# A change to a kernel

A Trainium2 kernel in raw Bass. Each change is traced through the code before it is run; then its result is given, and at the end why.

## The inputs

From the reference program:

~~~python
D_MODEL = 1024
BATCH = 1
SEQ = 256
DEPTH = 2
GRID_W = 64
N_BRANCH = 4
BRANCH_W = 256
HEAD_DIM = 64
ATT_HEADS = 4
ATT_KV_HEADS = 2
ATT_BLOCK = 128
ROPE_THETA = 10000.0
QK_EPS = 1e-6
RW_HEADS = 4
RW_DECAY_LORA = 64
RW_A_LORA = 64
RW_G_LORA = 128
RW_GN_EPS = 64e-5
RW_SIZES = (BRANCH_W, BRANCH_W, BRANCH_W, RW_DECAY_LORA, RW_DECAY_LORA, RW_A_LORA, RW_G_LORA)
RW_COLS = sum(RW_SIZES)
S5_GROUP = 16
S5_GROUPS = BRANCH_W // S5_GROUP
S5_STATE = 64
ML_HEADS = 4
ML_CHUNK = 64
ML_CONV_W = 5
IN_SIZES = (ATT_HEADS * HEAD_DIM, ATT_KV_HEADS * HEAD_DIM, ATT_KV_HEADS * HEAD_DIM, RW_COLS, BRANCH_W,
            2 * BRANCH_W, BRANCH_W, 2 * ML_HEADS, 2 * ML_HEADS, BRANCH_W)
IN_COLS = sum(IN_SIZES)
D_FF = 2816
N_EXPERTS = 8
TOP_K = 2
D_FF_EXPERT = 3584
N_DENSE = (DEPTH + 1) // 2
N_MOE = DEPTH // 2
ALPHA = (2 * DEPTH) ** 0.25
BETA = (8 * DEPTH) ** -0.25
LN_EPS = 1e-5
kernel_name = 'hybrid_gated_parallel_encoder'
~~~

The reference program's inputs, by name, type and shape:

~~~text
x: float32 [1, 256, 1024]
w_in: float32 [2, 1024, 2896]
b_in: float32 [2, 2896]
att_gq: float32 [2, 64]
att_gk: float32 [2, 64]
rw_mix: float32 [2, 2, 1088]
rw_w0: float32 [2, 2, 256]
rw_w2: float32 [2, 2, 64, 256]
rw_a0: float32 [2, 256]
rw_a2: float32 [2, 64, 256]
rw_g2: float32 [2, 128, 256]
rw_kk: float32 [2, 256]
rw_ka: float32 [2, 256]
rw_rk: float32 [2, 4, 64]
rw_ln_g: float32 [2, 256]
rw_ln_b: float32 [2, 256]
s5_lam_re: float32 [2, 2, 16, 64]
s5_lam_im: float32 [2, 2, 16, 64]
s5_log_dt: float32 [2, 2, 16]
s5_b_re: float32 [2, 16, 64, 16]
s5_b_im: float32 [2, 16, 64, 16]
s5_c_re: float32 [2, 2, 16, 16, 64]
s5_c_im: float32 [2, 2, 16, 16, 64]
s5_d: float32 [2, 256]
s5_glu_w: float32 [2, 256, 256]
s5_glu_b: float32 [2, 256]
ml_conv_w: float32 [2, 5, 512]
ml_conv_b: float32 [2, 512]
ml_ib: float32 [2, 2, 4]
ml_fb: float32 [2, 2, 4]
w_gate: float32 [2, 4, 1024, 1024]
b_gate: float32 [2, 4, 1024]
w_branch: float32 [2, 4, 256, 1024]
w_out: float32 [2, 1024, 1024]
ln1_g: float32 [2, 1024]
ln1_b: float32 [2, 1024]
ffn_w1: float32 [1, 1024, 2816]
ffn_w3: float32 [1, 1024, 2816]
ffn_w2: float32 [1, 2816, 1024]
moe_router: float32 [1, 1024, 8]
moe_w1: float32 [1, 8, 1024, 3584]
moe_w3: float32 [1, 8, 1024, 3584]
moe_w2: float32 [1, 8, 3584, 1024]
ln2_g: float32 [2, 1024]
ln2_b: float32 [2, 1024]
~~~

## The kernel

This version passes the check below. Parts that the changes do not touch are left out, as marked.

~~~python
from contextlib import ExitStack
import numpy as np
import concourse.bass as bass
from concourse import mybir
from concourse.alu_op_type import AluOpType as ALU
F32 = mybir.dt.float32
I32 = mybir.dt.int32
U32 = mybir.dt.uint32
ACT = mybir.ActivationFunctionType
AX = mybir.AxisListType.X
P = 128
T = 256
TT = T // P
D = 1024
# ... lines 15 to 18 left out
HD = 64
CH = 64
NCH = T // CH
# ... lines 22 to 26 left out
CAP = 88
# ... lines 28 to 62 left out
def constants():
# ... lines 64 to 86 left out
    j, i = (p % CH)[:, None], np.arange(CH)[None, :]
    put("cmask", np.concatenate([j < i, j <= i, j > i, j >= i], 1))
    lm = []
    for d in range(2):
        for lev in range(6):
            s = 1 << lev
# ... lines 93 to 96 left out
    put("reset", np.broadcast_to((t % CH != 0), (P, T)))
# ... lines 98 to 114 left out
def encoder(nc, A):
    with ExitStack() as ctx:
# ... lines 117 to 120 left out
        banks = [ctx.enter_context(nc.psum_tensor(f"bank{i}", [P, 512], F32)) for i in range(8)]
        RB = 6
        ring = sb("ring", [P, RING, UNIT])
        x_tok = sb("x_tok", [P, TT, D])
# ... lines 125 to 156 left out
        ident = C("ident")
        EPS6, EPSG, EPSL, HALFPI = (C("eps", k, 1) for k in range(4))
        S = {n: sem(n) for n in (
            "bank_filled", "act_freed", "dve_freed", "act_step", "dve_step", "pool_step", "x_loaded", "ident_loaded", "cst_loaded", "pv_loaded", "pm_loaded", "pv2_loaded", "pm2_loaded",
            "lnp_loaded", "ln_cols_loaded", "xT_ready", "xT_ready_dve", "p_ready", "pads_zeroed", "unit_used", "stored",
            "at_qg", "at_sq", "at_rs", "at_qr", "at_v", "at_max", "at_exp", "at_p", "at_pT", "at_done",
            "rw_params", "rw_scaled", "rw_shift", "rw_th", "rw_tg", "rw_sg", "rw_ta", "rw_tw", "rw_gate", "rw_kk",
            "rw_sq", "rw_ss", "rw_bonus", "rw_V", "rw_cum", "rw_exp", "rw_feat", "rw_tok", "rw_M", "rw_CT", "rw_P",
# ... lines 165 to 169 left out
            "mg_gate", "mg_sum", "mg_done", "ln_sum", "ln_sd", "ln_z", "ln_z2", "ln_done", "dn_half", "h_filled", "h_silu",
# ... lines 171 to 178 left out
        issued = {}
        def inc(ins, name):
            issued[name] = issued.get(name, 0) + 1
            return ins.then_inc(S[name], 1)
        def stepper(eng, own):
            def step(ins, name=None, hold=True):
                name = name or own
                inc(ins, name)
                if hold:
                    eng.wait_ge(S[name], issued[name])
# ... lines 189 to 193 left out
        def add_unit(key, src, shape):
# ... lines 195 to 197 left out
            dst = slot(u)[:, 0:n].rearrange(f"p ({' '.join(names)}) -> p {' '.join(names)}",
                                            **dict(zip(names, shape)))
            units[key] = u
            stream.append((key, src, dst))
        first_ff = {}
        for L in range(DEPTH):
            for k, (j, n) in enumerate(IN_UNITS):
# ... lines 205 to 234 left out
        rw_AR = area(6400, 4, NCH, 2, CH)
        rw_BT, rw_KT = area(8448, 4, T), area(9472, 4, T)
        rw_tot, rw_etot = area(10496, 4, NCH), area(10512, 4, NCH)
        rw_Bt, rw_Kt, rw_Vt = area(10528, 4, NCH, HD), area(11552, 4, NCH, HD), area(12576, 2, NCH, HD)
        rw_MM = area(13088, 4, NCH, 4, CH)
        rw_X, rw_XT = area(17184, 16, CH), area(18208, 16, CH)
# ... lines 241 to 267 left out
        merged = x_tok.rearrange("p a d -> p (a d)").rearrange("p (k t) -> p k t", k=KT)
# ... lines 269 to 279 left out
        def gates_done(L, br, k):
            return 16 * L + GATES.index((br, k)) + 1
        def sums_done(L, br, k):
            return 16 * L + 4 * BRANCHES.index(br) + k + 1
        extra = [area(UNIT * k, UNIT) for k in range(EX_RING - RING)]
        ln_gb = area(9216, 2, D)
        ln_bs, ln_mv, ln_rstd = area(11264, TT, 2, 6), area(11288, TT, 2), area(11292, TT)
# ... lines 287 to 289 left out
        ys = area(12836, D)
        sel, selw, selwT = area(15396, TT, CAP), area(18640, TT, P), area(15780, T)
        ro = area(16036, 40, 16)
        logitsT = area(16800, T)
        yT = area(17100, 2, KT, CAP)
        z_sum = xT.rearrange("p k t -> p (k t)").rearrange("p (a d) -> p a d", a=TT)
        nine = [area(16676 + 20 * k, TT, NE + 2) for k in range(3)]
        rank9, choice9, weight9 = (a[:, :, 0:NE + 1] for a in nine)
        def resid(doubled):
            return C("resid", P * doubled, P)
        XT_READY = ("xT_ready", "xT_ready_dve")
# ... lines 301 to 308 stand in the diff
        BLOCKS = EX_STEPS // EX_RING
        HIDDEN_BANK, HIDDEN_LAST = (0, 1, 0, 1, 0, 1, 4), (3, 3, 2, 2, 2, 2, 7)
        ACTIVE_H = ff_h.rearrange("p a b -> p (a b)")[:, 0:EX_RING * CAP].rearrange("p (a b) -> p a b", a=EX_RING)
        ex_slot, ex_loaded = [], []
        for m in range(EX_RING):
            if m < len(extra):
                ex_slot.append(extra[m])
                ex_loaded.append((extra_loaded[m], 0))
            else:
                u = first_ff[1] + m - len(extra)
                ex_slot.append(slot(u))
                ex_loaded.append((slot_loaded[u % RING], slot_uses(u) - 1))
        @block.tensor
        def _(pe):
            def open_bank(name, release):
                n = len(jobs)
                if n >= RB:
                    pe.wait_ge(S[jobs[n - RB][0]], jobs[n - RB][1])
                count = 1 + sum(r == release for r, _ in jobs)
                jobs.append((release, count))
                job_at[name] = n
                return banks[n % RB]
            def fill(ins):
                inc(ins, "bank_filled")
            mm = nc.tensor.matmul
            def unit_ends(key, name):
                unit_end[units[key]] = (name, issued[name])
            def transposed_x(call, ready):
                b = []
                for tt in range(TT):
                    ready(tt)
                    for g in range(4):
                        if tt == 0:
                            b.append(open_bank(("xT", call, g), XT_READY[g % 2]))
                        for k in range(2):
                            last = nc.tensor.transpose(b[g][:, k * T + tt * P:k * T + (tt + 1) * P],
                                                       x_tok[:, tt, (2 * g + k) * P:(2 * g + k + 1) * P], ident)
                        if tt == TT - 1:
                            fill(last)
            def residual(bank, tt, hf, doubled):
                for q in range(4):
                    last = mm(bank[:, q * P:(q + 1) * P], xT[:, 4 * hf + q, tt * P:(tt + 1) * P], resid(doubled),
                              start=(q == 0), stop=False, skip_group_check=True)
                return last
            def project(L):
                j = 0
                for k, (j0, n) in enumerate(IN_UNITS):
                    w = unit_wait(pe, ("in", L, k))
                    for i in range(n):
# ... lines 358 to 371 left out
                        if bank_full and j // 2 == S5_BU_AT:
                            s5_inputs(L)
                        if bank_full and j // 2 in S5_READ_AT:
                            s5_read(L, S5_READ_AT[j // 2])
# ... lines 376 to 382 left out
            def rotations(L):
# ... lines 384 to 389 left out
                for tt in range(TT):
                    last = nc.tensor.transpose(b[:, tt * P:(tt + 1) * P], proj[:, V0, 2 + tt * P:2 + (tt + 1) * P],
                                               ident)
                fill(last)
            def attention(L):
# ... lines 395 to 403 left out
                for n in range(4):
                    pe.wait_ge(S["at_p"], 4 * L + n + 1)
                    b = open_bank(("pT", L, n), "at_pT")
                    for st in range(2):
                        for tt in range(TT):
                            last = nc.tensor.transpose(b[:, st * T + tt * P:st * T + (tt + 1) * P],
                                                       at_p[:, n, tt, st * P:(st + 1) * P], ident)
# ... lines 411 to 422 left out
            def rwkv(L):
# ... lines 424 to 436 left out
                for q in range(2):
                    b = open_bank(("rwV", L, q), "rw_V")
                    for ch in range(NCH):
                        for h in (0, 64):
                            last = mm(b[h:h + 64, ch * 64:(ch + 1) * 64], rw_sh[h:h + 64, 4 + q, ch * CH:(ch + 1) * CH],
                                      ident[h:h + 64, h:h + 64], start=True, stop=True)
                    fill(last)
                pe.wait_ge(S["rw_sq"], L + 1)
                b = open_bank(("rwss", L), "rw_ss")
                fill(mm(b[:, :], C("sum64"), rw_gate2(), start=True, stop=True))
                pe.wait_ge(S["rw_sg"], L + 1)
                b = open_bank(("rwg", L), "rw_gate")
                for q in range(2):
                    last = mm(two(b)[:, q, :], M("g2", q * P, P), rw_sh[:, 7, :], start=True, stop=True)
                fill(last)
                gate(L, 0, 0)
                pe.wait_ge(S["rw_bonus"], L + 1)
                b = open_bank(("rwb", L), "dve_freed")
                fill(mm(b[:, :], C("sum64"), rw_bonus_in(), start=True, stop=True))
# ... lines 456 to 469 stand in the diff
                        for c in range(2):
                            ch = 2 * cp + c
                            for k, src in enumerate((rw_BT, rw_KT)):
                                for h in (0, 64):
                                    last = mm(b[h:h + 64, (2 * c + k) * P:(2 * c + k + 1) * P],
                                              src[h:h + 64, dp, ch * CH:(ch + 1) * CH],
                                              rw_AR[h:h + 64, dp, ch, :, :].rearrange("p a b -> p (a b)"),
# ... lines 477 to 482 stand in the diff
                        ml_rows(L)
                    for d in range(2):
                        n = 12 * L + 2 * lev + d
                        pe.wait_ge(S["rw_CT"], n + 1)
                        if lev:
                            pe.wait_ge(S["rw_X"], 10 * L + 2 * (lev - 1) + d + 1)
                        b = open_bank(("rwP", L, lev, d), "rw_P" if lev else "rw_X")
                        for m in range(8):
                            for h in (0, 64):
                                x = rw_X[h:h + 64, 8 * d + m, :] if lev else ident[h:h + 64, h:h + 64]
                                last = mm(b[h:h + 64, m * 64:(m + 1) * 64], rw_CT[h:h + 64, 8 * d + m, :], x,
                                          start=True, stop=True)
                        fill(last)
                    for d in range(2):
                        if lev == 0:
                            continue
                        n = 12 * L + 2 * lev + d
                        pe.wait_ge(S["rw_P"], n - 2 * L - 1)
                        pe.wait_ge(S["rw_XT"], n - 1)
                        if lev < 5:
                            b = open_bank(("rwQ", L, lev, d), "rw_X")
# ... lines 504 to 508 left out
                        b = open_bank(("rwQT", L, lev, d), "rw_XT")
# ... lines 510 to 514 left out
                pe.wait_ge(S["rw_tok"], 8 * (L + 1))
                pe.wait_ge(S["rw_XT"], 12 * (L + 1))
                for s in range(NCH):
                    lanes = [(dp, (s if dp < 2 else NCH - 1 - s), h) for dp in range(4) for h in (0, 64)]
                    rw_S = rw_S2[:, s % 2, :, :]
                    pe.wait_ge(S["rw_S"], NCH * L + s + 1)
                    b = open_bank(("rwZ", L, s), "rw_Z")
                    for dp, ch, h in lanes:
                        o = b[h:h + 64, dp * 64:(dp + 1) * 64]
                        mm(o, rw_AR[h:h + 64, dp, ch, 0, :], rw_S[h:h + 64, dp, :], start=True, stop=False)
                        last = mm(o, rw_MM[h:h + 64, dp, ch, 2, :], rw_Vt[h:h + 64, dp % 2, ch, :], start=False, stop=True)
                    fill(last)
                    pe.wait_ge(S["rw_Z"], NCH * L + s + 1)
                    b = open_bank(("rwU", L, s), "rw_U")
                    for dp, ch, h in lanes:
                        last = mm(b[h:h + 64, dp * 64:(dp + 1) * 64], rw_XT[h:h + 64, dp * 4 + ch, :],
                                  rw_Z[h:h + 64, dp, :], start=True, stop=True)
                    fill(last)
                    pe.wait_ge(S["rw_U"], NCH * L + s + 1)
                    if s < NCH - 1:
                        b = open_bank(("rwS", L, s), "dve_freed")
                        for dp, ch, h in lanes:
                            o = b[h:h + 64, dp * 64:(dp + 1) * 64]
                            mm(o, rw_Bt[h:h + 64, dp, ch, :], rw_U[h:h + 64, dp, :], start=True, stop=False)
                            last = mm(o, rw_Kt[h:h + 64, dp, ch, :], rw_Vt[h:h + 64, dp % 2, ch, :], start=False,
# ... lines 540 to 542 left out
                    for dp, ch, h in lanes:
                        o = b[h:h + 64, dp * 64:(dp + 1) * 64]
                        mm(o, rw_S[h:h + 64, dp, :], rw_AR[h:h + 64, dp, ch, 1, :], start=True, stop=False)
                        mm(o, rw_U[h:h + 64, dp, :], rw_MM[h:h + 64, dp, ch, 1, :], start=False, stop=False)
                        last = mm(o, rw_Vt[h:h + 64, dp % 2, ch, :], rw_MM[h:h + 64, dp, ch, 3, :], start=False,
# ... lines 548 to 550 left out
            def rwkv_mean(L):
                pe.wait_ge(S["rw_Y"], NCH * (L + 1))
# ... lines 553 to 562 left out
            def s5_inputs(L):
                pe.wait_ge(S[("pm_loaded", "pm2_loaded")[L]], 16)
                pe.wait_ge(S["p_ready"], 12 * L + 1)
                for i in range(S5T):
                    h = 32 * (i % 4)
                    b = open_bank(("bu", L, i), "s5_bu")
                    for k, name in enumerate(("bre", "bim")):
# ... lines 570 to 600 left out
            def ml_rows(L):
                pe.wait_ge(S["ml_rows"], L + 1)
                b = open_bank(("mlT", L), "ml_col")
                for k, row in enumerate((6, 7, 8, 9)):
                    for tt in range(TT):
                        last = nc.tensor.transpose(b[:, k * 16 + tt * 8:k * 16 + tt * 8 + 8],
                                                   ml_row[row][0:8, tt * P:(tt + 1) * P], ident[0:8, 0:8])
                fill(last)
            def mlstm(L):
                rwkv_mean(L)
                b = open_bank(("mlv", L), "ml_v")
                for tt in range(TT):
                    for ct in range(2):
                        last = nc.tensor.transpose(b[:, tt * W + ct * P:tt * W + (ct + 1) * P],
                                                   proj[:, MV0 + ct, 2 + tt * P:2 + (tt + 1) * P], ident)
                fill(last)
                pe.wait_ge(S["ml_qk"], L + 1)
                def scores(h):
# ... lines 619 to 625 left out
                    for d in range(2):
                        r = 4 * d + h
                        last = mm(two(b)[:, d, :], ident[0:8, r:r + 1].to_broadcast([8, P]), ml_row[4 + d][0:8, :],
# ... lines 629 to 654 left out
                for ct in range(2):
                    for tt in range(TT):
                        last = nc.tensor.transpose(b[:, ct * T + tt * P:ct * T + (tt + 1) * P],
                                                   ml_h[:, tt, ct * P:(ct + 1) * P], ident)
# ... lines 659 to 762 left out
            def experts():
# ... lines 764 to 845 left out
                total = lambda k: mm(banks[FINAL_BANK[k]][:, :], ident, z_sum[:, k // 2, (k % 2) * 512:(k % 2 + 1) * 512],
# ... lines 847 to 854 left out
                for hf in range(2):
                    pe.wait_ge(S[("ys_lo", "ys_hi")[hf]], 1)
                    for tt in range(TT):
                        last = mm(banks[FINAL_BANK[2 * tt + hf]][:, :], selwT[0:CAP, tt * P:(tt + 1) * P],
                                  ys[0:CAP, hf * 512:(hf + 1) * 512], start=False, stop=True, skip_group_check=True)
# ... lines 860 to 894 left out
        def bank_of(eng, key):
            n = job_at[key]
            eng.wait_ge(S["bank_filled"], n + 1)
            return banks[n % RB]
# ... lines 899 to 903 left out
        def _(act):
            step = stepper(act, "act_step")
            f = nc.scalar.activation
            def read_xT(call):
                for g in (0, 2):
                    b = bank_of(act, ("xT", call, g))
                    if call == 0:
                        ins = nc.scalar.copy(xT[:, 2 * g:2 * g + 2, :], two(b))
# ... lines 912 to 916 left out
                    step(ins, "xT_ready", hold=False)
            def gate(L, br, k):
# ... lines 919 to 925 left out
                step(ins, "mg_gate", hold=False)
            def project(L):
                act.wait_ge(S["pads_zeroed"], L + 1)
                for k in range((NTILE + 1) // 2):
# ... lines 930 to 934 left out
                    step(ins, "p_ready", hold=False)
                    if k == S5_BU_AT:
                        for i in range(S5T):
                            b = bank_of(act, ("bu", L, i))
                            step(nc.scalar.copy(s5_bu[:, i, :, :], two(b)), "s5_bu", hold=False)
                    if k in S5_ANGLE_AT:
                        s5_angles(L, S5_ANGLE_AT[k])
                act.wait_ge(S["p_ready"], 12 * (L + 1))
            def attention(L):
# ... lines 944 to 948 left out
                for n in range(4):
# ... lines 950 to 954 left out
                    step(ins, "at_exp", hold=False)
                gate(L, 2, 3)
                for n in range(4):
                    b = bank_of(act, ("pT", L, n))
                    step(nc.scalar.copy(at_pT[:, n, :, :], two(b)), "at_pT", hold=False)
# ... lines 960 to 971 left out
            def beside(L, lev):
                r = ml_row
                if lev == 1:
                    act.wait_ge(S["ml_conv"], L + 1)
                    step(f(flat(ml_th), flat(ml_y), ACT.Tanh, scale=0.5), "ml_tanh")
                    step(f(ml_so, proj[:, MO0:MO0 + 2, 2:2 + T], ACT.Tanh, scale=0.5), "ml_o", hold=False)
                if lev == 2:
# ... lines 979 to 982 left out
                if lev == 5:
                    act.wait_ge(S["ml_col"], L + 1)
                    step(f(ml_em[:, :, :], ml_col[:, :, 8:12], ACT.Exp, scale=-1.0), "ml_em")
            def rwkv(L):
# ... lines 987 to 1002 left out
                for q in range(2):
                    b = bank_of(act, ("rwV", L, q))
                    step(nc.scalar.copy(rw_Vt[:, q, :, :].rearrange("p a b -> p (a b)"), b[:, 0:T]), "rw_V")
                b = bank_of(act, ("rwss", L))
                step(f(rw_AR.rearrange("p a b c d -> p (a b c d)")[:, 0:512], b[:, :], ACT.Sqrt), "rw_ss")
                b = bank_of(act, ("rwg", L))
                step(nc.scalar.copy(flat(rw_gate), b[:, :]), "rw_gate")
                gate(L, 0, 0)
                gate(L, 0, 1)
                act.wait_ge(S["rw_cum"], L + 1)
                for dp in range(4):
                    v = lambda a: a[:, dp, :].rearrange("p (c t) -> p c t", c=NCH)
                    f(rw_AR[:, dp, :, 0, :], v(rw_cex), ACT.Exp)
                    f(rw_AR[:, dp, :, 1, :], v(rw_cin), ACT.Exp)
# ... lines 1017 to 1027 stand in the diff
                        if lev == 0:
                            continue
                        b = bank_of(act, ("rwP", L, lev, d))
                        step(nc.scalar.copy(flat(rw_P[:, 8 * d:8 * d + 8, :]), b[:, :]), "rw_P")
                    beside(L, lev)
                for s in range(NCH):
                    b = bank_of(act, ("rwZ", L, s))
                    step(nc.scalar.copy(flat(rw_Z), b[:, 0:T]), "rw_Z")
                    b = bank_of(act, ("rwU", L, s))
                    step(nc.scalar.copy(flat(rw_U), b[:, 0:T]), "rw_U")
            def s5_angles(L, n):
# ... lines 1039 to 1043 left out
                step(f(flat(s5_cos[n % 2]), flat(s5_rn), ACT.Sin, scale=-6.2831850, bias=HALFPI), "s5_cos", hold=False)
                step(f(flat(s5_sin[n % 2]), flat(s5_fr), ACT.Sin, scale=6.2831850), "s5_sin")
            def s5_end(L):
# ... lines 1047 to 1055 left out
                step(nc.scalar.copy(flat(at_v), b[:, 0:T]), "at_v")
# ... lines 1057 to 1063 left out
            def mlstm(L):
# ... lines 1065 to 1067 left out
                for tt in range(TT):
                    ins = nc.scalar.copy(ml_vt[:, tt, :, 0:HD],
                                         b[:, tt * W:(tt + 1) * W].rearrange("p (h c) -> p h c", h=4))
                step(ins, "ml_v", hold=False)
# ... lines 1072 to 1074 left out
                def scaled(h):
# ... lines 1076 to 1078 left out
                    step(f(ml_S[:, h % 2, :, :], two(b), ACT.Copy, scale=1.0 / 32), "ml_S", hold=False)
                def weights(h):
                    act.wait_ge(S["ml_D"], 4 * L + h + 1)
                    e = ml_E.rearrange("p a b c -> p (a b c)")
                    step(f(e, e, ACT.Exp), "ml_E", hold=False)
# ... lines 1084 to 1093 left out
            def norm(k, scale):
                f(small[:, 60:61], C("ones", 0, 1), ACT.Sqrt)
                for tt in range(TT):
                    act.wait_ge(S["ln_sum"], TT * k + tt + 1)
                    step(f(ln_rstd[:, tt:tt + 1], ln_mv[:, tt, 1:2], ACT.Sqrt,
                           bias=C("eps", 5, 1) if scale == 0.5 else EPSL), "ln_sd", hold=False)
# ... lines 1100 to 1114 left out
            def experts():
                act.wait_ge(S["z_filled"], 4)
                for k in range(4):
                    nc.scalar.copy(z_sum[:, k // 2, (k % 2) * 512:(k % 2 + 1) * 512], banks[4 + k][:, :])\
# ... lines 1119 to 1122 left out
                with act.Fori(0, passes) as ps:
                    for e in range(NE):
# ... lines 1125 to 1127 left out
                        for s in range(EX_STEPS):
                            b = s // EX_RING
                            if s % EX_RING == 0:
# ... lines 1131 to 1133 left out
                                nc.scalar.copy(x_cols, x_tok[:, :, 2 * P * b:2 * P * (b + 1)])\
# ... lines 1135 to 1137 left out
                                nc.scalar.copy(y_cols[:, :, 0:CAP], yT[:, 1 - e % 2, 2 * b:2 * b + 2, :])\
# ... lines 1139 to 1148 left out
                nc.scalar.copy(ys[0:CAP, 0:512], banks[0][0:CAP, :]).then_inc(S["ys_lo"], 1)
# ... lines 1150 to 1179 left out
        def _(dve):
            step = stepper(dve, "dve_step")
            tt_, ts, stt, cp = (nc.vector.tensor_tensor, nc.vector.tensor_scalar, nc.vector.scalar_tensor_tensor,
# ... lines 1183 to 1189 left out
            def rotate(L):
                for n, (a, m) in enumerate(((0, 2), (2, 1))):
# ... lines 1192 to 1209 left out
            def attention_out(L):
                for n in range(4):
                    h = 64 * (n % 2)
                    b = bank_of(dve, ("att", L, n))
                    step(cp(brT[h:h + 64, 0, n // 2, :], b[h:h + 64, 0:T]), "at_done")
# ... lines 1215 to 1223 left out
            def s5_tables(L, part):
# ... lines 1225 to 1227 left out
                if part == 1:
# ... lines 1229 to 1233 left out
                    step(tt_(q(8), q(4), q(8), ALU.subtract))
                    step(ts(q(7), q(8), 2.0, None, ALU.mult))
                    step(ts(q(6), q(7), MAGIC, -MAGIC, ALU.add, ALU.add))
                    step(tt_(q(7), q(7), q(6), ALU.subtract))
# ... lines 1238 to 1241 left out
                    for n in range(11, 1, -1):
                        step(stt(q(13), q(13), 1.0 / n, q(12), ALU.mult, ALU.mult))
# ... lines 1244 to 1271 left out
            def beside(L, lev):
                r = [x[0:8, :] for x in ml_row]
                taps = ((0, 1), (2, 3, 4), (), (), (), ())[lev]
                for k in taps:
                    for j in range(4):
                        src = proj[:, MQ0 + j, k:k + T]
# ... lines 1278 to 1302 left out
                if lev == 4:
                    b = bank_of(dve, ("mlT", L))
                    for k in range(4):
                        d = k % 2
                        dst = ml_col[:, :, 8 * (k // 2) + 2 * d:8 * (k // 2) + 2 * d + 2].rearrange("p h t -> p t h")
                        ins = cp(dst, b[:, k * 16:(k + 1) * 16].rearrange("p (t r) -> p t r", t=2)[:, :, 4 * d:4 * d + 4])
                    step(ins, "ml_col")
            def rwkv(L):
# ... lines 1311 to 1359 left out
                step(cp(flat(rw_cex[:, 2:4, :]), flat(rw_cin[:, 2:4, :])))
                step(cp(flat(rw_cin[:, 2:4, :]), flat(rw_kt_tmp())), "rw_cum")
                dve.wait_ge(S["rw_exp"], L + 1)
                for d in range(2):
                    r = slice(2 * d, 2 * d + 2)
                    tt_(flat(rw_KT[:, r, :]), flat(rw_BT[:, r, :]), flat(rw_kp), ALU.mult)
                    for q in range(2):
                        v = lambda a: a[:, q, :].rearrange("p (c t) -> p c t", c=NCH)
                        tt_(rw_AR[:, 2 * d + q, :, 0, :], rw_AR[:, 2 * d + q, :, 0, :], v(rw_kk), ALU.mult)
                        tt_(rw_AR[:, 2 * d + q, :, 1, :], rw_AR[:, 2 * d + q, :, 1, :], v(R_), ALU.mult)
                for d in range(2):
                    r = slice(2 * d, 2 * d + 2)
                    ins = tt_(flat(rw_BT[:, r, :]), flat(rw_BT[:, r, :]), flat(rw_a), ALU.mult)
                step(ins, "rw_feat")
                for dp in range(4):
                    for c2 in range(2):
                        b = bank_of(dve, ("rwM", L, dp, c2))
                        mask = C("cmask", 2 * CH * (dp // 2), 2 * CH)
                        step(tt_(rw_MM[:, dp, 2 * c2:2 * c2 + 2, :, :].rearrange("p c (k a) t -> p (c k) (a t)", k=2),
                                 b[:, :].rearrange("p (m c) -> p m c", m=4), bc(mask, 1, 4), ALU.mult), "rw_M",
                             hold=False)
                dve.wait_ge(S["rw_M"], issued["rw_M"])
                for lev in range(6):
                    for d in range(2):
                        dst = rw_CT[:, 8 * d:8 * d + 8, :]
                        src = rw_MM[:, 2 * d:2 * d + 2, :, 0, :].rearrange("p q c t -> p (q c) t")
                        step(tt_(dst, src, bc(C("lmask", (6 * d + lev) * CH, CH), 1, 8), ALU.mult), "rw_CT")
                    beside(L, lev)
                    for d in range(2):
                        if lev == 0:
                            eye, r = bc(C("eye64"), 1, 8), slice(8 * d, 8 * d + 8)
                            b = bank_of(dve, ("rwP", L, lev, d))
# ... lines 1392 to 1394 left out
                        if lev < 5:
                            b = bank_of(dve, ("rwQ", L, lev, d))
                            x = flat(rw_X[:, 8 * d:8 * d + 8, :])
                            step(tt_(x, b[:, :], x, ALU.add), "rw_X")
                        b = bank_of(dve, ("rwQT", L, lev, d))
# ... lines 1400 to 1402 left out
                for s in range(NCH):
                    ch = (s, NCH - 1 - s)
                    if s < NCH - 1:
# ... lines 1406 to 1408 left out
                        for d in range(2):
                            ins = tt_(new[:, 2 * d:2 * d + 2, :], rw_T[:, 2 * d:2 * d + 2, :],
                                      bc(rw_etot[:, 2 * d:2 * d + 2, ch[d]], 2, HD), ALU.mult)
                        step(ins, "rw_S")
                    b = bank_of(dve, ("rwY", L, s))
                    for d in range(2):
                        y = rw_Y[:, :, ch[d] * CH:(ch[d] + 1) * CH]
                        src = b[:, d * P:(d + 1) * P].rearrange("p (q t) -> p q t", q=2)
                        ins = cp(y, src) if s < 2 else tt_(y, src, y, ALU.add)
# ... lines 1418 to 1421 left out
            def rwkv_centre(L):
                b = bank_of(dve, ("rwmu", L))
                step(tt_(flat(rw_yc), b[:, :], flat(rw_Y), ALU.subtract), "dve_freed")
# ... lines 1425 to 1434 left out
            def rw_kt_tmp():
                return rw_KT[:, 0:2, :]
            def output_weights(L):
# ... lines 1438 to 1444 left out
                    step(tt_(cc(0), cc(0), cc(3), ALU.subtract))
# ... lines 1446 to 1450 left out
            def s5(L):
                q = lambda k: s5_q[:, k, :]
                for n in range(4):
# ... lines 1454 to 1460 left out
                    step(tt_(s5_t1, br, cos, ALU.mult), hold=False)
# ... lines 1462 to 1464 left out
                    back = slice(None, None, -1) if d else slice(None)
# ... lines 1466 to 1471 left out
                    step(ins, "s5_z", hold=False)
                    step(tt_(s5_t2, bi, cos, ALU.mult))
                    step(tt_(s5_t1, br, sin, ALU.mult))
                    step(tt_(s5_t2, s5_t2, s5_t1, ALU.subtract))
# ... lines 1476 to 1487 left out
                for k in range(2):
                    ins = stt(s5_y[:, k, :], proj[:, U0 + k, 2:2 + T], V("s5d", k), banks[6 + k][:, 0:T], ALU.mult,
# ... lines 1490 to 1495 left out
                step(stt(flat(s5_g), flat(s5_g), 1.0, flat(s5_y), ALU.add, ALU.mult), "s5_g")
                rotate(L)
                dve.wait_ge(S["s5_glu"], L + 1)
                step(stt(flat(s5_u), flat(s5_u), 1.0, flat(s5_g), ALU.add, ALU.mult))
                step(ts(flat(brT[:, 2, :, :]), flat(s5_u), 0.25, None, ALU.mult), "s5_done")
            def mlstm(L):
# ... lines 1502 to 1507 left out
                def exponents(h):
                    b = bank_of(dve, ("mlG", L, h))
                    for d in range(2):
                        for st in range(2):
                            win = C("win", 3 * P * d + P * (1 - st), T)
                            ins = stt(ml_E[:, d, st, :], two(b)[:, d, :], ml_col[:, h, 2 * d + st:2 * d + st + 1], win,
# ... lines 1514 to 1520 left out
                def read(h):
# ... lines 1522 to 1531 left out
                    for tt in range(TT):
                        ins = stt(ml_h[:, tt, h * HD:(h + 1) * HD], v[:, 2 + tt, 0:HD], dn[:, 2 + tt:3 + tt],
# ... lines 1534 to 1548 left out
            def read_xT(call):
                for g in (1, 3):
                    b = bank_of(dve, ("xT", call, g))
                    if call == 0:
                        ins = cp(xT[:, 2 * g:2 * g + 2, :], two(b))
# ... lines 1554 to 1558 left out
                    step(ins, "xT_ready_dve", hold=False)
            def products(L, br, quarters):
                for k in quarters:
                    b = bank_of(dve, ("br", L, br, k))
                    dve.wait_ge(S["mg_gate"], gates_done(L, br, k))
                    dst = flat(merged[:, 2 * k:2 * k + 2, :])
                    t = mg_t if br else mg_t0
                    step(stt(dst if br == 2 else t, gate_chunk(br, k), 1.0, b[:, :], ALU.add, ALU.mult), "mg_sum")
                    if br != 2:
                        step(tt_(dst, dst, t, ALU.add), "mg_done" if br == NBR - 1 else None)
            def dense_sums(tt, hf):
                if tt:
                    dve.wait_ge(S["unit_used"], used_before["dense"] + FF_STEPS)
                return banks[2 + 2 * tt + hf][:, :]
            def norm(k, sums, scale, name=None):
                for tt in range(TT):
# ... lines 1575 to 1594 stand in the diff
                    dve.wait_ge(S["unit_used"], s - 3 + before)
                tt_(ff_h[:, i, 0:n], ff_sl[:, i % 2, 0:n], bank[:, n:2 * n], ALU.mult).then_inc(S["h_ready"], 1)
            def dense():
                for s in range(4):
                    gate_hidden(s, s, T, banks[s % 2])
                for s in range(4, FF_STEPS):
                    gate_hidden(s, s % 4, T, banks[s % 2], used_before["dense"])
                    if s == S5_TABLES_AT[0]:
                        dve.wait_ge(S["pv2_loaded"], 16)
                        params(1)
                    if s in S5_TABLES_AT:
                        s5_tables(1, S5_TABLES_AT.index(s))
# ... lines 1607 to 1609 left out
            def router():
# ... lines 1611 to 1613 left out
                step(cp(logitsT[0:NE, :], b[0:NE, 0:T]), "ro_logits", hold=False)
                b = bank_of(dve, ("logits",))
                step(cp(R(1), b[:, 0:16]), "dve_freed")
# ... lines 1617 to 1620 left out
                step(cp(R(3), ro_idx[:, :, :].rearrange("p a b -> p (a b)")))
                m, ix = w2_(R(2)), w2_(R(3))
                step(tt_(R(4)[:, 0:2], m[:, :, 1], m[:, :, 0], ALU.subtract), "ro_diff")
# ... lines 1624 to 1635 left out
                step(cp(R(10), b[:, 0:16]))
# ... lines 1637 to 1640 left out
                step(cp(n_pass[:, :], R(11)[:, 1:2]), "passes_ready", hold=False)
                for dst, src in ((rank9, R(10)), (choice9, R(0)), (weight9, R(8))):
                    cp(dst[:, :, 0:NE], w2_(src))
                    ins = cp(dst[:, :, NE:NE + 1], w2_(src)[:, :, 0:1])
                step(ins)
                step(ts(rank9[:, :, NE:NE + 1], rank9[:, :, NE:NE + 1], float(CAP), None, ALU.subtract))
            def experts():
# ... lines 1648 to 1659 left out
                def normed(dst, kt, src):
                    return ts(dst[:, kt, :], src, ln_cols[:, 2, 0, kt:kt + 1], ln_cols[:, 2, 1, kt:kt + 1], ALU.mult,
                              ALU.add)
                def expert(it, e):
# ... lines 1664 to 1666 left out
                    for s in range(EX_STEPS):
# ... lines 1668 to 1670 left out
                        if s == 1:
                            dve.wait_ge(S["selw_turned"], it + 1)
                            cp(selwT[0:CAP, :], banks[6][0:CAP, 0:T]).then_inc(S["wT_ready"], 1)
                        if s == 2:
                            choose(e + 1)
                        if i == 3:
                            dve.wait_ge(S["y_turned"], at + b + 1)
                            cp(ys_part[0:CAP, :], banks[6][0:CAP, 2 * P:4 * P]).then_inc(S["ys_ready"], 1)
# ... lines 1679 to 1686 left out
                        if b == BLOCKS - 1:
                            dve.wait_ge(S["xg_ready"], KT * it + 2 * KT)
                            cp(flat(xg), flat(xg_next)).then_inc(S["xg_moved"], 1)
# ... lines 1690 to 1696 left out
                        for hf in range(2):
                            src, dst = banks[2 + hf][:, 0:4 * CAP], flat(y[:, 4 * hf:4 * hf + 4, :])
                            ins = tt_(dst, src, dst, ALU.add) if b else cp(dst, src)
# ... lines 1700 to 1714 left out
                with dve.Fori(0, passes) as ps:
                    for e in range(NE):
                        expert(dve.snap(ps * NE + e), e)
                    ts(rank9, rank9, float(CAP), None, ALU.subtract).then_inc(S["rank_moved"], 1)
                    dve.wait_ge(S["rank_moved"], ps + 1)
                dve.wait_ge(S["selw_turned"], passes * NE + 1)
                cp(selwT[0:CAP, :], banks[6][0:CAP, 0:T]).then_inc(S["wT_ready"], 1)
                dve.wait_ge(S["yT_turned"], 2)
                cp(ys[0:CAP, 512:D], banks[1][0:CAP, :]).then_inc(S["ys_hi"], 1)
# ... lines 1724 to 1731 left out
            for L in range(DEPTH):
# ... lines 1733 to 1737 left out
                norm(2 * L, lambda tt, hf: bank_of(dve, ("out", L, 2 * tt + hf))[:, :], 0.5, "ln_z")
# ... lines 1739 to 1746 left out
                else:
# ... lines 1748 to 1750 left out
                    norm(3, lambda tt, hf: banks[FINAL_BANK[2 * tt + hf]][:, :], 1.0)
        @block.sync
        def _(sp):
            def load(u, end=None):
                _, src, dst = stream[u]
# ... lines 1756 to 1758 left out
                sp.dma_start(dst, src).then_inc(slot_loaded[u % RING], 16)
            for tt in range(TT):
                sp.dma_start(x_tok[:, tt, :], A["x"][tt * P:(tt + 1) * P, :]).then_inc(S["x_loaded"], 16)
# ... lines 1762 to 1780 left out
            def expert_unit(steps, s, src):
                sp.wait_ge(S["unit_used"], steps + (used_before["experts"] + s - EX_RING + 1))
                sp.dma_start(ex_slot[s % EX_RING], src).then_inc(ex_loaded[s % EX_RING][0], 16)
# ... lines 1784 to 1797 left out
            for n in range(2 * TT):
                tt, o = n // 2, slice((n % 2) * 512, (n % 2 + 1) * 512)
                sp.wait_ge(S["ln_done"], n + 1)
                sp.dma_start(A["out"][tt * P:(tt + 1) * P, o], x_tok[:, tt, o]).then_inc(S["stored"], 16)
            sp.wait_ge(S["stored"], 16 * 2 * TT)
        @block.gpsimd
        def _(pool):
# ... lines 1805 to 1838 left out
            pool.dma_start(ln_gb[:, :, :], A["ln"].partition_broadcast(P)).then_inc(S["lnp_loaded"], 16)
# ... lines 1840 to 1889 left out
    for L in range(DEPTH):
# ... lines 1891 to 1955 left out
~~~

## The check

Each version is built for the chip and then run in the instruction-level simulator with its race detector on. The run must end, and the outputs must be finite and agree with the reference within bounds. A version can fail by a data race, a semaphore race, a deadlock, NaN or inf, wrong values, a read of memory that it has not written, or a refusal by the build. The simulator fills memory that was never written with NaN and refuses most reads of bytes that still belong to an earlier tile.

## Change 1, to the kernel above

~~~diff
--- before.py
+++ after.py
@@ -301,8 +301,8 @@
         def wait_xT(eng, call, g):
             eng.wait_ge(S[XT_READY[g % 2]], 2 * call + g // 2 + 1)
         FILL_GATES = {1: (0, 3), 2: (1, 0), 3: (1, 1), 4: (1, 2), 5: (1, 3)}
-        ROWS_LEVEL = 3
-        S5_BU_AT, S5_READ_AT, S5_ANGLE_AT = 1, {5: 0, 8: 1, 11: 2}, {1: 0, 3: 1, 6: 2, 9: 3}
+        ROWS_LEVEL, TOKENS_LEVEL = 3, (1, 2)
+        S5_BU_AT, S5_READ_AT, S5_ANGLE_AT = 1, {6: 0, 8: 1, 11: 2}, {1: 0, 3: 1, 6: 2, 9: 3}
         S5_TABLES_AT, S5_WEIGHTS_AT = (4, 7, 12), 16
         BRANCH_DONE = [("at_done", 4), ("rw_done", 1), ("s5_done", 1), ("ml_done", 1)]
         FINAL_BANK = (4, 5, 7, 3)
@@ -456,14 +456,6 @@
                 gate(L, 0, 1)
                 gate(L, 0, 2)
                 pe.wait_ge(S["rw_feat"], L + 1)
-                for k, src in enumerate((rw_BT, rw_KT)):
-                    for dp in range(4):
-                        b = open_bank(("rwt", L, k, dp), "rw_tok")
-                        for ch in range(NCH):
-                            for h in (0, 64):
-                                last = mm(b[h:h + 64, ch * 64:(ch + 1) * 64], src[h:h + 64, dp, ch * CH:(ch + 1) * CH],
-                                          ident[h:h + 64, h:h + 64], start=True, stop=True)
-                        fill(last)
                 for dp in range(4):
                     for cp in range(2):
                         b = open_bank(("rwM", L, dp, cp), "rw_M")
@@ -477,6 +469,14 @@
                                               start=True, stop=True)
                         fill(last)
                 for lev in range(6):
+                    if lev in TOKENS_LEVEL:
+                        k = TOKENS_LEVEL.index(lev)
+                        for dp in range(4):
+                            b = open_bank(("rwt", L, k, dp), "rw_tok")
+                            for cp in range(2):
+                                last = nc.tensor.transpose(b[:, cp * P:(cp + 1) * P],
+                                                           (rw_BT, rw_KT)[k][:, dp, cp * P:(cp + 1) * P], ident)
+                            fill(last)
                     if lev in FILL_GATES:
                         gate(L, *FILL_GATES[lev])
                     if lev == ROWS_LEVEL + 1:
@@ -1017,11 +1017,16 @@
                 f(flat(rw_etot), flat(rw_tot), ACT.Exp)
                 step(f(flat(rw_BT), flat(rw_cin), ACT.Exp, scale=-1.0), "rw_exp")
                 gate(L, 0, 2)
-                for k, dst in enumerate((rw_Bt, rw_Kt)):
-                    for dp in range(4):
-                        b = bank_of(act, ("rwt", L, k, dp))
-                        step(nc.scalar.copy(dst[:, dp, :, :].rearrange("p a b -> p (a b)"), b[:, 0:T]), "rw_tok")
                 for lev in range(6):
+                    if lev in TOKENS_LEVEL:
+                        k = TOKENS_LEVEL.index(lev)
+                        for dp in range(4):
+                            b = bank_of(act, ("rwt", L, k, dp))
+                            for odd in (0, 64):
+                                for h in (0, 64):
+                                    ins = nc.scalar.copy((rw_Bt, rw_Kt)[k][h:h + 64, dp, odd // 64::2, :],
+                                                         b[odd:odd + 64, 0:T].rearrange("p (c t) -> p c t", c=2)[:, :, h:h + 64])
+                            step(ins, "rw_tok", hold=False)
                     for d in range(2):
                         if d == 0 and lev in FILL_GATES:
                             gate(L, *FILL_GATES[lev])
@@ -1575,20 +1580,22 @@
                     for hf in range(2):
                         step(nc.vector.bn_stats(ln_bs[:, tt, hf, :], sums(tt, hf)), hold=hf == 1)
                     step(nc.vector.bn_aggr(ln_mv[:, tt, :], flat(ln_bs[:, tt, :, :])), "ln_sum")
+                    if k == 3:
+                        dve.wait_ge(S["lnp_loaded"], 16)
+                        for hf in range(2):
+                            o = slice(hf * 512, (hf + 1) * 512)
+                            step(stt(x_tok[:, tt, o], sums(tt, hf), ln_mv[:, tt, 0:1], ln_gb[:, 0, o], ALU.subtract,
+                                     ALU.mult), hold=hf == 1)
                     dve.wait_ge(S["ln_sd"], TT * k + tt + 1)
                     step(nc.vector.reciprocal(ln_rstd[:, tt:tt + 1], ln_rstd[:, tt:tt + 1]))
                     for hf in range(2):
-                        step(ts(x_tok[:, tt, hf * 512:(hf + 1) * 512], sums(tt, hf), ln_mv[:, tt, 0:1],
-                                ln_rstd[:, tt:tt + 1], ALU.subtract, ALU.mult), name, hold=False)
-                if k == 3:
-                    dve.wait_ge(S["lnp_loaded"], 16)
-                    dve.wait_ge(S["dve_step"], issued["dve_step"])
-                    for tt in range(TT):
-                        for hf in range(2):
-                            o = slice(hf * 512, (hf + 1) * 512)
-                            step(tt_(x_tok[:, tt, o], x_tok[:, tt, o], ln_gb[:, 0, o], ALU.mult))
-                            step(tt_(x_tok[:, tt, o], x_tok[:, tt, o], ln_gb[:, 1, o], ALU.add), "ln_done",
-                                 hold=False)
+                        o = slice(hf * 512, (hf + 1) * 512)
+                        if k == 3:
+                            step(stt(x_tok[:, tt, o], x_tok[:, tt, o], ln_rstd[:, tt:tt + 1], ln_gb[:, 1, o], ALU.mult,
+                                     ALU.add), "ln_done", hold=False)
+                        else:
+                            step(ts(x_tok[:, tt, o], sums(tt, hf), ln_mv[:, tt, 0:1], ln_rstd[:, tt:tt + 1], ALU.subtract,
+                                    ALU.mult), name, hold=False)
             def gate_hidden(s, i, n, bank, before=None):
                 dve.wait_ge(S["h_silu"], s + 1)
                 if before is not None:
~~~

### Trace

1. The diff, hunk by hunk.
 - Constants: `TOKENS_LEVEL = (1, 2)` is new. `S5_READ_AT` moves its first key from 5 to 6.
 - PE `rwkv`: the eight `rwt` jobs before `rwM` go. Four return at level 1 (source `rw_BT`) and four at level 2 (`rw_KT`), as 128x128 transposes into ring banks, released by `rw_tok`.
 - ACT `rwkv`: the eight contiguous copies go. At levels 1 and 2, four copies of [64, 2, 64] per job fill `rw_Bt` or `rw_Kt`. Only the fourth increments `rw_tok`, without a hold.
 - DVE `norm`: for `k == 3`, gamma is applied before rstd, and rstd and beta follow in a second instruction. This touches `x_tok`, `ln_gb`, `ln_mv`, `ln_rstd`, `dve_step`, `ln_done`.

2. Read move: does `s5_read(L, 0)` after tile 6 close a cycle with ACT? ACT makes angles 0 at k=1, 1 at k=3, 2 at k=6. PE reaches the read under `if bank_full and j // 2 in S5_READ_AT`, apparently once tile 6 is complete (lines 358 to 371, with the fill, are left out). ACT's tile 6 then needs nothing from the read, and DVE s5 n=0, a producer of the read, needs of these angles only angles 0. If DVE n=1 waits for read 0, angles 1 already exist. Read 1 stays at 8. The body of `s5_read` is left out; no cycle appears in the printed part.

3. Layout of the transposes. The old matmul gave `b[h+m, 64*ch+n] = src[h+n, dp, 64*ch+m]`: partition is token, column is feature. The new bank holds `b[p, 128*cp+f] = src[f, dp, 128*cp+p]`. With p = odd+t, the token is 128*cp+odd+t, so the chunk is 2*cp+odd/64. With f = h+n, the columns are `[:, :, h:h+64]`. The destination `[h:h+64, dp, odd // 64::2, :]` names chunks 0,2 for odd=0 and 1,3 for odd=64. First case dp=0, odd=0, h=64: bank partitions 0-63, columns 64-127 and 192-255, go to partitions 64-127, chunks 0 and 2. Last case odd=64, h=64: chunks 1 and 3. Both equal the old contents. The four copies cover all 2*2*2 blocks of a dp, so nothing stays unwritten.

4. Legality. The transpose output is F32 in one bank, 256 columns of 512. Input is [128,128] with the 128-wide `ident`. The ACT copies start at partitions 0 or 64 and have equal shapes on both sides. Does ACT allow a source at 64 and destination at 0? The Trainium skill ("SBUF — State Buffer") says that each operand has its own start address and takes its partitions from dim 0; nothing there ties the two starts. Steps on chunks are free-dimension steps. No operand fault is found.

5. Ring ordering before the levels. Jobs now run rwss, rwg, gate(0,0), rwb, gate(0,1), gate(0,2), M0..M7. With `RB = 6`, M0 waits for rwss, M3 for rwb, M5 for gate(0,2), M6 for M0. ACT reads gate(0,2) right after `rw_exp`, and PE issued it before waiting for `rw_feat`. DVE reads M in order. All these are reachable.

6. Level 0 and 1. Jobs: P00, P01, t0..t3, gate(0,3), P10, P11. t0 waits for M4, t3 for M7, all freed by DVE. The gate waits for P00, freed by `rw_X` at level 0. P11 waits for t0: `rw_tok` >= 1. ACT at level 1 takes rwt 0..3, then the gate, then P10, P11, matching PE's order. `beside` comes after them on ACT, as before.

7. Level 2. Level 1 leaves P10, P11, Q10, QT10, Q11, QT11 (placement of Q and QT in the partly omitted loop). t4 waits for P10, t6 for Q10, t7 for QT10; then gate(1,0) waits for Q11. DVE reads Q10 after its `beside(L, 1)`, and ACT's `beside(L, 1)` waits only for `ml_conv`, which must come from that work. ACT then waits for t4. No loop is closed. Levels 3 to 5 use the same relations as before, with no tok job.

8. Counts. `open_bank` gives rwt jobs the counts 8L+1 to 8L+8, in PE order; ACT issues one increment per job, in the same order. The scan waits `pe.wait_ge(S["rw_tok"], 8 * (L + 1))` before `rw_Bt`, so in layer 1 it is 16. It closes the reads of both destinations.

9. Only the fourth copy increments: can a bank be refilled, or `rw_Bt` read, with an earlier copy unfinished? The Trainium skill's PSUM page says that the ScalarE queue is strict FIFO; its ScalarE page allows back-to-back ACTIVATEs to overlap by about 93 ns, so full completion order is not literally stated. The printed `rw_exp` step likewise follows nine activations with one increment, and PE and DVE consume all of them. The checker therefore accepts in-order ACT completion there. The dropped hold protects nothing on ACT, which does not read `rw_Bt` afterward.

10. Lifetime of the sources. `rw_BT` occupies 8448-9471 and `rw_KT` 9472-10495. They are now read until level 2, while `rw_CT` and the `ml_*` work are written from level 0 and `rw_P` from level 1. Printed neighbours are clear: `rw_AR` ends at 8448, `rw_tot` starts at 10496, `rw_Bt` at 10528, `rw_MM` at 13088, `rw_X` at 17184, `rw_XT` at 18208. The addresses of `rw_CT`, `rw_P` and the `ml_*` buffers are in lines left out. If one aliased 8448-10495 it could be a race or give wrong values; no printed line shows it.

11. Does DVE write these sources itself at the levels? Its printed level code writes `rw_CT`, `rw_X` and the `beside` buffers. `rw_kt_tmp()` over `rw_KT` is used before `rw_cum`, ahead of `rw_exp` and `rw_feat`. The last printed source write is the `rw_BT` multiply with `rw_feat`, and PE waits on `rw_feat` before all of it.

12. Norm, k=3, tt=0. `bn_aggr` holds on `ln_sum`, so the mean is complete. Two `stt` write `(sum-mean)*gamma`, reading one PSUM operand and `ln_gb` in SBUF. The wait `lnp_loaded` >= 16 comes before them. The second holds on `dve_step`, whose target includes the first. After `ln_sd`, reciprocal holds, then `x_tok*rstd + beta` is written in place. Algebra equals the old result. For tt=1 indices move to the other half of `x_tok`; nothing overlaps.

13. Does the earlier `x_tok` write hit an old reader? ACT's `x_cols` copies precede its `ys_lo` increment, and PE waits for `ys_lo` before the final sums that DVE reads. PE's reads of `x_tok` precede those sums too. DVE's wait before `norm(3, ...)` is in lines left out, but `bn_stats` already needed it. `ln_rstd` is not needed for the first multiply.

14. Could the `lnp_loaded` wait now block ACT? ACT waits for `ln_sum`, incremented before it for tt=0. For tt=1 `ln_sum` follows the load. The pool's load would deadlock only if it waited for a later norm step; its wait is left out.

15. `ln_done` reaches 4 in order (0,0),(0,1),(1,0),(1,1), and SP stores n in that order. Each increment is on the last write of its half. Store of tt=0 runs beside DVE work on tt=1, a different region.

16. Forecast: every printed relation closes. The riskiest access is the PE read of `rw_KT` at level 2, whose producer is closed by `pe.wait_ge(S["rw_feat"], L + 1)`; only an unseen alias in the omitted area lines could break it. Next is the `rw_Bt` scatter, closed by the `rw_tok` wait. A pass is expected, with a data race as the residual risk.

Verdict before the run: it passes the check (chance of passing: 74 in 100).

### Result

The version failed with a data race.

~~~text
PsumBankConflict: PSUM bank conflict (core 0): PE WRITE(bank1) and the earlier DVE READ(bank1) both use PSUM bank 1, partitions 0-31, and nothing orders them: the earlier instruction is DVE instruction #276 and engine PE is only synchronized with DVE instructions through #275.
Prior Instruction I-7791 : DVE TensorTensor wait:S[bank_filled]>=80 out=[dt.float32@arena_set+18208:[[19328, 128], [1, 512]]] in=[dt.float32@bank1_set:[[512, 128], [1, 512]], dt.float32@arena_set+18208:[[19328, 128], [1, 512]]] op=AluOpType.add  update:S[rw_XT]++1
Current Instruction I-896 :  PE Matmult wait:S[rw_XT]>=1 out=[dt.float32@bank1_set:[[512, 128], [1, 128]]] in=[dt.float32@cst_set:[[4008, 128], [1, 128]], dt.float32@arena_set+10240:[[19328, 128], [1, 128]]] start_tensor_calc=True stop_tensor_calc=True is_transpose=True tile_size=(128, 128) tile_position=(0, 0) 
~~~

## Trying a fix

PE's transpose writes bank 1 while DVE's add, instruction #276, may still read it. Source 10240 is `rw_KT`, 9472 + 3 * 256, so the job is rwt k=1, dp=3, level 2. DVE waits for 80 fills: its job is 79, rwQT level 1, d=0; the transpose is job 85 = 79 + `RB`. `open_bank` counts jobs and records `rw_XT` >= 1. The scan's `12 * (L + 1)` against ten rwQT jobs shows two increments per layer at level 0, likely in left-out lines, so this read is increment 12L+3. Formerly level 2's first wait on `rw_CT` preceded such reuse; the moved jobs stand before it. PE must wait for 12L+3 before these jobs. A local wait leaves the other rwQT reuses alone: each follows its level's `rw_CT` wait or the scan's `rw_XT` wait.

~~~diff
--- before.py
+++ after.py
@@ -472,4 +472,6 @@
                     if lev in TOKENS_LEVEL:
                         k = TOKENS_LEVEL.index(lev)
+                        if k:
+                            pe.wait_ge(S["rw_XT"], 12 * L + 2 * lev - 1)
                         for dp in range(4):
                             b = open_bank(("rwt", L, k, dp), "rw_tok")
~~~

The wait is for 3 in layer 0 and 15 in layer 1, exactly the read of rwQT level 1, d=0. PE has already filled every bank that this read needs, and DVE needs no level 2 token job before it, so no cycle appears. Extra increments cannot break a wait for at least a count. The remaining risk is a second fault in later code: a left-out buffer over `rw_BT` or `rw_KT`, or the reordered norm. Chance of passing: 83 in 100.

The patched version passed the check.

The pass shows that the added wait removes the reported race, which was in layer 0, and finds no second fault; the patched version was not run on a chip. The patch cures the race and keeps the whole change. "PE must wait for 12L+3 before these jobs" is too broad: only the `dp` 3 job reuses that bank. The other three are ordered behind the DVE read without need. "Extra increments cannot break a wait for at least a count" is false as a general statement: increments that come before the one meant let the wait pass early, which is this very fault. Here the later increments of `rw_XT` are harmless because they are ordered after those that the wait counts. Correcting the `rw_XT` count in `open_bank` would mend it too. The level-0 increments rest partly on left-out lines.

## Why change 1 failed

A release count derived from jobs names the read that frees the bank only if the semaphore has had exactly one increment per job up to that read; that rule follows from `count = 1 + sum(r == release for r, _ in jobs)`. Before the change the explicit waits of level 2 hid the low count. A run on the chip would be at risk too: the Trainium skill's PSUM page says that an overlapping TensorE write and VectorE read of one bank and quadrant raises `PSUM_COLLISION` and mostly corrupts the read.

The trace in hindsight. Step 7 went wrong at "t7 for QT10". It found the right pair of jobs but took the ring wait as real protection, testing it only for a cycle. Step 8 compared job counts with increments for `rw_tok` alone. The printed `pe.wait_ge(S["rw_XT"], n - 1)` gave the mismatch away: at level 2, d=0 of layer 0 it asks for 3 where the ring asks for 1.

Step 5 to 7's method, listing which job each new job displaces, was enough once the count was also checked. Step 16's "every printed relation closes" is therefore false. Its fear of an aliased `rw_KT` was not the fault, and the patched version passed with these late reads and with the rewritten norm.

To carry over. When jobs are inserted into a shared bank ring whose release counts are derived from jobs, compare each displaced job's count with every increment of its semaphore, including those made without a job. Then check whether the explicit waits that masked a low count still precede the reuse.
